# A change to a kernel

A Trainium2 kernel in Tile. Each change is traced through the code before it is run; then its result is given, and at the end why.

## The inputs

From the reference program:

~~~python
D_MODEL = 1024
BATCH = 1
SEQ = 512
DEPTH = 2
GRID_W = 64
CTX_LEN = 256
CHUNK = GRID_W
N_EVEN = (DEPTH + 1) // 2
N_ODD = DEPTH // 2
EPS = 1e-6
GDN_HEADS = 4
GDN_DK = 128
GDN_DV = 128
GDN_QK = GDN_HEADS * GDN_DK
GDN_V = GDN_HEADS * GDN_DV
SHORT_CONV = 3
GLA_HEADS = 4
GLA_DK = 64
GLA_DV = 128
GLA_QK = GLA_HEADS * GLA_DK
GLA_V = GLA_HEADS * GLA_DV
GLA_GATE_RANK = 16
GLA_GATE_TAU = 16.0
AB_SIZES = (GDN_QK, GDN_QK, GDN_V, GDN_V, 2 * GDN_HEADS, 2 * GDN_HEADS, GLA_QK, GLA_QK, GLA_V, GLA_V, 2 * GLA_GATE_RANK)
AB_SPLITS = tuple(sum(AB_SIZES[: i + 1]) for i in range(len(AB_SIZES) - 1))
AB_WIDTH = sum(AB_SIZES)
MIX_WIDTH = GDN_V + GLA_V
HY_ORDER = 2
HY_SHORT = 3
HY_EMB = 33
HY_BANDS = (HY_EMB - 1) // 2
HY_HIDDEN = 64
HY_MIN_DECAY = math.log(1e-2) / 1.5
HY_MAX_DECAY = math.log(1e-2) / 0.3
HY_SHIFT = 0.05
D_FF = -(-8 * D_MODEL // (3 * 256)) * 256
D_FF_2 = 2816
FFN_RES_SCALE = 0.5
RMS_EPS = 1e-6
PLE_DIM = 256
QBLK = 128
A_HEADS = 8
B_HEADS = 8
def setup_inputs(seed=0):
    out = dict(first_inputs(seed))
    for name, value in second_inputs(seed + 1).items():
        if name != "x":
            out[name + "_2"] = value
    return out
def setup_inputs(seed=0):
    import zlib
    import numpy as np
    out = dict(_drawn_inputs(seed))
    spreads = {}
    factors = {'c_ctx': 3.422,
     'norm1_w': 6.455,
     'norm2_w': 6.483,
     'gdn_norm_w': 8.0,
     'gla_gate_b': 8.0,
     'gla_norm_w': 8.0,
     'hy_pos_b1': 3.112,
     'hy_freq': 8.0,
     'ple_norm_2': 200.0,
     'ev_sinks_2': 18.161,
     'ev_cq_norm_2': 8.0,
     'ev_ckv_norm_2': 6.489,
     'ffb_norm_2': 8.0,
     'od_b_f_2': 22.44,
     'od_w_in_2': 5.12,
     'od_w_out_2': 5.211}
    for name, (base, spread) in spreads.items():
        noise = np.random.default_rng([zlib.crc32(name.encode()), seed]).standard_normal(out[name].shape)
        drawn = base * np.exp(spread * noise) if base else spread * noise
        out[name] = jnp.asarray(drawn.astype(out[name].dtype))
    for name, factor in factors.items():
        out[name] = (out[name] * factor).astype(out[name].dtype)
    return out
~~~

## The kernel

This version passes the check below. Parts that the changes do not touch are left out, as marked.

~~~python
import math
from contextlib import ExitStack, contextmanager
import numpy as np
import concourse.bass as bass
import concourse.tile as tile
from concourse import mybir
F32 = mybir.dt.float32
F32R = mybir.dt.float32r
BF16 = mybir.dt.bfloat16
U32 = mybir.dt.uint32
AF = mybir.ActivationFunctionType
ALU = mybir.AluOpType
AX = mybir.AxisListType
PSUM = bass.MemoryType.PSUM
DRAM = bass.MemoryType.DRAM
P = 128
T = 512
TC = 256
# ... lines 19 to 22 left out
CH = 64
TWO_PI = 2.0 * math.pi
MAGIC = 12582912.0
class Net:
    def __init__(self, tc, A, out, ctx):
# ... lines 28 to 30 left out
        self.cp = e(tc.tile_pool(name="cp", bufs=1))
        self.dram = e(tc.tile_pool(name="dr", bufs=1, space=DRAM))
    def pool(self, name, side=None):
        return self.tc.tile_pool(name=name, bufs=1, side=side, reuse_waits="tile")
# ... lines 35 to 40 left out
    def ring(self, raw=4, hi=3, lo=3, side=None):
        old = getattr(self, "wp", None), getattr(self, "wb", None)
# ... lines 43 to 46 left out
    def const(self, name, shape, dtype=F32, pool=None, queue=None):
# ... lines 48 to 50 left out
    def tmp(self, shape=(P, T), dtype=F32, tag="t", bufs=None):
        bufs = self.tn if tag == "t" else bufs
        pool = self.tq if tag in ("rstd", "rq", "rk", "cv2") and self.tq else self.tp
        return pool.tile(list(shape), dtype, name=tag, tag=tag, bufs=bufs)
    @contextmanager
    def psum(self, **tags):
        old = getattr(self, "ps", None), getattr(self, "pb", None)
        with self.tc.tile_pool(name="ps", bufs=1, space=PSUM, reuse_waits="tile") as self.ps:
            self.pb = tags
            yield
        self.ps, self.pb = old
    def pt(self, tag, n=T):
        return self.ps.tile([P, T], F32, name=tag, tag=tag, bufs=self.pb[tag])[:, :n]
# ... lines 64 to 69 left out
    def act(self, out, in_, func, bias=None, scale=None, accum=None):
        kw = {}
        if bias is not None:
            kw["bias"] = bias
        if scale is not None:
            kw["scale"] = scale
        if accum is not None:
            kw["accum_out"] = accum
        return self.nc.scalar.activation(out, in_, func, **kw)
    def explog(self):
        self.tc.keep_in_program_order(self.nc.scalar.preload_act_table_set("natural_log_exp_and_others"))
    def tt(self, out, a, b, op):
        return self.nc.vector.tensor_tensor(out, a, b, op=op)
# ... lines 83 to 88 left out
    def stt(self, out, a, s, b, op0, op1):
        return self.nc.vector.scalar_tensor_tensor(out, a, s, b, op0=op0, op1=op1)
# ... lines 91 to 102 left out
    def raw(self, src, kc, n, tag="wr"):
# ... lines 104 to 107 left out
        for p0, p1, s in src:
# ... lines 109 to 111 left out
        mm = self.nc.tensor.matmul
        mm(ps, lhsT=wh, rhs=xh, start=first, stop=False)
        mm(ps, lhsT=wh, rhs=xl, start=False, stop=False)
        mm(ps, lhsT=wl, rhs=xh, start=False, stop=last)
    def mm(self, ps, lhsT, rhs, start=True, stop=True):
        self.nc.tensor.matmul(ps, lhsT=lhsT, rhs=rhs, start=start, stop=stop)
    def tr(self, ps, in_):
        k = in_.shape[0]
        self.nc.tensor.transpose(ps, in_, self.ident[:k, :k])
# ... lines 121 to 164 left out
        def tile_(tag, shape=(P, T), bufs=2):
# ... lines 166 to 203 left out
    def pieces(self, w, c0, n, kc, k0=0):
        step = 1024 // n
# ... lines 206 to 210 left out
    def acc(self, ps, pcs, u, xh, xl, kc, base=0, tot=None):
# ... lines 212 to 218 left out
        for pc in pcs:
            for u, ps in enumerate(pss):
                self.acc(ps, [pc], u, xh, xl, kc)
    def linear(self, w, c0, ntile, xh, xl, evict, kc=KD):
# ... lines 223 to 234 left out
    def ffn(self, xh, xl, rstd, wg, wu, wd, coef, late=()):
        ev = self.resid(coef)
        late = list(late)
        with self.tc.tile_pool(name="ffn", bufs=1, reuse_waits="tile") as fp:
            hh = fp.tile([P, 12, T], F32R, name="hh")
            hl = fp.tile([P, 12, T], F32R, name="hl")
            for f0, nf in ((0, 12), (12, 10)):
                for j0 in range(0, nf, 2):
# ... lines 243 to 247 left out
                    for u in range(2):
                        pg, pu = pgs[u], pus[u]
# ... lines 250 to 265 left out
                for o in range(0, KD, 2):
                    pa = [self.pmm(), self.pmm()]
                    for k in range(0, nf, 4):
                        m = min(4, nf - k)
                        wh, wl = self.piece(self.w3(wd, o * P, 256, f0 + k, m), m, 256)
                        for u in range(2):
                            self.acc(pa[u], [(0, m, wh, wl)], u, hh[:, k:], hl[:, k:], m, k, nf)
                    for u in range(2):
                        ev(o + u, pa[u])
                    if late:
                        self.mod_cols(*late.pop(0))
    def setup(self):
        nc = self.nc
        self.c2 = self.const("c2", [P, KD, 2], queue=nc.scalar)
        self.ident = self.const("ident", [P, P], queue=nc.scalar)
# ... lines 281 to 286 left out
    def setup_late(self):
# ... lines 288 to 292 left out
        nc.vector.tensor_copy(self.identb, self.ident)
# ... lines 294 to 304 left out
    def mod_block(self, i, nb, tag="sm", rings=("wr",), bufs=None):
        w = self.A["mod_w"][i]
        ps = self.pt(tag)
        for q in range(4):
            if bufs is not None:
# ... lines 310 to 315 left out
        row = self.tmp()
        self.nc.scalar.copy(row, ps)
        p2 = self.pt(tag)
        for j in range(4):
            self.tr(p2[:, j * P:(j + 1) * P], row[:, j * P:(j + 1) * P])
        m = self.modc[i][:, 4 * nb:4 * nb + 4]
        self.nc.vector.tensor_reduce(m, p2.rearrange("p (j k m) -> p j m k", j=4, k=4)[:, :, 0:2], axis=AX.X, op=ALU.add)
        self.tt(m, m, self.modb[:, i, 4 * nb:4 * nb + 4].unsqueeze(2).to_broadcast([P, 4, 2]), ALU.add)
    def mod_cols(self, i, nb, tag="po"):
        w = self.A["mod_w"][i]
        acc = self.tmp(tag="cv", bufs=2)
        for q in range(4):
            r = self.raw(self.w3(w, nb * 512, 512, 2 * q, 2), 2, 512)
            for k in range(2):
# ... lines 330 to 332 left out
                else:
                    self.stt(acc, r[:, k], c, acc, ALU.mult, ALU.add)
# ... lines 335 to 337 left out
        o = slice(4 * nb, 4 * nb + 4)
        self.tt(self.modc[i][:, o, 0], p[:, 0:4], self.modb[:, i, o], ALU.add)
    def modcol(self, i, part, m=0):
        return self.modc[i][:, 8 * part:8 * part + 8, m]
    def gsc(self, i, part, gain, m=0, step=KD):
        t = self.cp.tile([P, KD], F32, name=f"gsc{i}{part}{m}")
        for k in range(0, KD, step):
            s = slice(k, k + step)
            self.stt(t[:, s], self.modcol(i, part, m)[:, s], 1.0, gain[:, s], ALU.add, ALU.mult)
        return t
    def conv(self, ps, n, taps, j, out):
        t = self.tmp(tag="cv", bufs=2)[:, :n]
        self.act(t, ps, AF.Copy, scale=taps[:, j, 1:2])
        t2 = self.tmp(tag="cv2", bufs=1)[:, :n]
        self.stt(t2[:, 1:n], ps[:, 0:n - 1], taps[:, j, 0:1], t[:, 1:n], ALU.mult, ALU.add)
        self.nc.vector.tensor_copy(t2[:, 0:1], t[:, 0:1])
        self.stt(out[:, 0:n - 1], ps[:, 1:n], taps[:, j, 2:3], t2[:, 0:n - 1], ALU.mult, ALU.add)
        self.nc.vector.tensor_copy(out[:, n - 1:n], t2[:, n - 1:n])
    def ab(self, dbg):
        nc, A, tc = self.nc, self.A, self.tc
        wgt = A["ab_w_in"][0]
        zs = self.dram.tile([4, P, T], F32, name="zs")
        self.gd = self.dram.tile([16, T + TC], F32, name="gd")
        outer = ExitStack()
        bp = outer.enter_context(self.pool("abt", "right"))
        cq = outer.enter_context(self.pool("cq", "right"))
        big = lambda name, tag, shape, dtype=F32: cq.tile(list(shape), dtype, name=name, tag=tag, bufs=1)
        right, banks = ExitStack(), ExitStack()
        banks.enter_context(self.psum(mm=2, sm=2, lg=3, lo=1))
        with ExitStack() as left:
            self.ap = right.enter_context(self.pool("abi", "right"))
            right.enter_context(self.temps(5, "right"))
            right.enter_context(self.ring(3, 3, 3, "right"))
            ch = big("ch", "c0", [P, KD, TC], F32R)
            cl = big("cl", "c1", [P, KD, TC], F32R)
# ... lines 373 to 379 stand in the diff
                tab["lk"] = lp.tile([P, 2, T + TC], F32, name="lk")
                self.lmask = lp.tile([P, 2, P], U32, name="lmask")
                tab["gws"] = lp.tile([32, 2, 256], F32, name="gla_gw")
                tab["gwb"] = lp.tile([P, 2, 2], F32, name="gla_gb")
                with self.pool("hyf") as hp:
                    start = self.ab_start(ch, cl, raw, big("rawc", "c2", [P, KD, TC]))
                    next(start)
                    if self.filters:
# ... lines 388 to 393 left out
                    for t, n in ((lreset, "lreset"), (masks, "masks"), (self.lmask, "lmask"), (tab["gws"], "gla_gw"), (tab["gwb"], "gla_gb")):
# ... lines 395 to 403 left out
                with self.pool("abg") as self.up:
                    tab["kT"] = big("kT", "c3", [P, 4, T + TC])
                    tab["vtok"] = big("vtok", "c4", [P, 6, T])
                    tab["ol"] = big("ol", "c2", [P, 4, T])
                    self.ab_in(wgt, xh, xl, ch, cl, lambda: big("qT", "c1", [P, 4, T]))
                    for n in ("kT", "qT", "vtok", "lq", "lk", "lvt", "gs"):
                        self.dbg(dbg, n, tab[n])
            with self.pool("abu") as self.up:
# ... lines 412 to 415 left out
                self.up2 = left.enter_context(self.pool("abu2", "right"))
                self.up3 = left.enter_context(self.pool("abu3", "right"))
# ... lines 418 to 437 left out
        for j0 in range(0, KD, 2):
            pss = [self.pt(t) for t in (("lo", "lg"), ("mm", "mm"), ("lg", "lg"), ("lo", "sm"))[j0 // 2]]
            for k0 in (4, 0):
                wh, wl = self.piece(self.w3(A["ab_w_out"][0], j0 * P, 256, k0, 4), 4, 256)
                for u in range(2):
                    for k in range(4):
                        c = slice(u * P, u * P + P)
# ... lines 445 to 449 left out
        self.ctx.enter_context(self.psum(mm=4, sm=2, po=2))
    def gate(self, pool, o, z, rc, g):
        pb = self.norm_row(pool, rc)
        self.stt(o, o, self.ghn[:, g:g + 1], z, ALU.mult, ALU.mult)
        self.tt(o, o, pb, ALU.mult)
# ... lines 455 to 465 left out
    def norm_cols(self, pool, heads, scale, tag="nc"):
        p = self.psm()
        i = 0
        for o in heads:
            n = o.shape[-1]
# ... lines 471 to 476 left out
        self.act(sd, p[:, :i], AF.Sqrt, bias=self.eps, scale=scale)
# ... lines 478 to 498 left out
        for nb, bufs in blocks:
# ... lines 500 to 530 left out
    def ab_in(self, wgt, xh, xl, ch, cl, make_q):
        nc, A, ap = self.nc, self.A, self.ap
        tab = self.tab
        kT, vtok, lq, lk, lvt, gs, gt, zs = (tab[n] for n in ("kT", "vtok", "lq", "lk", "lvt", "gs", "gt", "zs"))
        taps = ap.tile([P, 12, 3], F32, name="taps")
        nc.sync.dma_start(taps, A["ab_taps"])
        def both(c0, ev, ev_c):
            pcs = self.pieces(wgt, c0, 256, KD)
            for u in range(2):
                if ev_c is not None:
                    ps = self.pmm()[:, :TC]
                    self.acc(ps, pcs, u, ch, cl, KD)
                    ev_c(u, ps)
                ps = self.pmm()
                self.acc(ps, pcs, u, xh, xl, KD)
                ev(u, ps)
# ... lines 547 to 584 left out
        for r0, n, o in ((32, 4, 0), (64, 4, 4), (96, 8, 8)):
            nc.sync.dma_start(self.gd[o:o + n], gs[r0:r0 + n])
        for t in range(6):
            pt = self.psm()[:, :P]
            self.tr(pt, gs[:, t * P:(t + 1) * P])
            nc.scalar.copy(gt[:, t], pt)
        both(2320, lambda u, ps: nc.scalar.copy(lk[:, u, 0:T], ps), lambda u, ps: nc.scalar.copy(lk[:, u, T:T + TC], ps))
        for half in range(2):
            pcs = self.pieces(wgt, 2576 + half * 256, 256, KD)
            for t in (4, 5, 0, 3, 1, 2):
                a_h, a_l, tt0 = (xh, xl, t) if t < 4 else (ch, cl, t - 4)
                s = slice(tt0 * P, tt0 * P + P)
# ... lines 597 to 601 left out
                nc.scalar.copy(lvt[:, t, half * 256:half * 256 + 256], ps)
        zero = self.tmp().rearrange("p (h c) -> p h c", h=4)
        nc.gpsimd.memset(zero, 0.0)
        self.scratch(zero)
        both(2064, lambda u, ps: nc.scalar.mul(lq[:, u], ps, 0.125), None)
        def ev_k(base, dst, tile0, ctx):
            off, n = (T, TC) if ctx else (0, T)
            def ev(u, ps):
                self.conv(ps, n, taps, tile0 + base + u, dst[:, base + u, off:off + n])
            return ev
        def ev_v(base, ctx):
            off, n, t0 = (T, TC, 4) if ctx else (0, T, 0)
            def ev(u, ps):
# ... lines 615 to 618 left out
                for t in range(n // P):
                    self.tr(pt[:, t * P:(t + 1) * P], v[:, t * P:(t + 1) * P])
                nc.scalar.copy(vtok[:, t0:t0 + n // P, h * P:(h + 1) * P], pt.rearrange("p (t e) -> p t e", e=P))
            return ev
        def l2(heads, scale):
            rc = self.norm_cols(self.tp, heads, 1.0)
            if scale != 1.0:
                self.ts(rc, rc, scale, ALU.mult)
            i = 0
            for o in heads:
                m = o.shape[-1] // P
                self.tt(o, o, self.norm_row(self.tp, rc[:, i:i + m]), ALU.mult)
                i += m
        def keys(u0):
            both(512 + u0 * P, ev_k(u0, kT, 4, 0), ev_k(u0, kT, 4, 1))
        def queries(u0):
            if u0 == 0:
                tab["qT"] = make_q()
            both(u0 * P, ev_k(u0, tab["qT"], 0, 0), None)
        def values(u0):
            both(1024 + u0 * P, ev_v(u0, 0), ev_v(u0, 1))
        order = [[4, 5, 0, 1, 2, 3], [5, 4, 3, 2, 1, 0]]
        units = [(d, order[d][k]) for k in range(6) for d in range(2)]
        self.done = [set(), set()]
        self.Sg = [None, None]
        def gla(n):
            for _ in range(n):
                self.gla_unit(*units.pop(0))
# ... lines 647 to 650 left out
        self.act(kT, kT, AF.Silu)
        l2([kT[:, h, a:b] for h in range(4) for a, b in ((0, T), (T, T + TC))], 1.0)
# ... lines 653 to 663 left out
        self.act(tab["qT"], tab["qT"], AF.Silu)
        l2([tab["qT"][:, h] for h in range(4)], 128 ** -0.5)
        self.explog()
        gla(2)
    def ab_z(self, wgt, xh, xl, zol):
        nc, tab = self.nc, self.tab
        zt = []
        def ev_z(j, ps):
            z = self.tmp()
            nc.scalar.copy(z, ps)
            zt.append(z)
        self.linear(wgt, 3088, 4, xh, xl, lambda j, ps: nc.scalar.copy(zol[:, j], ps))
        self.linear(wgt, 1536, 4, xh, xl, ev_z)
        self.act(zol, zol, AF.Silu)
        for j, z in enumerate(zt):
            self.act(z, z, AF.Silu)
            self.ts(z, z, self.ghn[:, 0:1], ALU.mult)
            nc.sync.dma_start(tab["zs"][j], z)
        heads = [tab["ol"][:, h] for h in range(4)]
        rc = self.norm_cols(self.tp, heads, 1.0 / 128)
        for h, o in enumerate(heads):
# ... lines 685 to 691 stand in the diff
        order = [[4, 5, 0, 1, 2, 3], [5, 4, 3, 2, 1, 0]]
        self.steps = [[(d, order[d][2 * k + i]) for i in range(2) for d in range(2)] for k in range(3)]
        self.st = {}
        self.S = [None, None]
        for k in range(2):
            self.prep1(k, 0)
            self.prep1(k, 2)
            self.gdn_solve(k)
    def prep1(self, k, i0):
        for i in (i0, i0 + 1):
            d, t = self.steps[k][i]
            self.st[d, t] = self.gdn_prep1(d, t, k, i)
    def ab_scan(self, k, z=None):
        if k == 0:
# ... lines 706 to 712 stand in the diff
        for i0 in (0, 2):
            for i in (i0, i0 + 1):
                d, t = self.steps[k][i]
                self.gdn_prep2(d, t, k, i, self.st[d, t])
# ... lines 717 to 725 stand in the diff
                    self.gdn_solve(2)
            if k == 2 and i0 == 2:
                for i in range(2, 4):
                    self.merge(self.steps[k][i][1], z)
    def merge(self, t, z):
        nc, u = self.nc, self.gtile
        s = slice(t * P, t * P + P)
        o = self.tab["og"][:, :, s]
        sq = u("om", 2, self.om)
        self.act(sq, o, AF.Square)
        p = self.pt("lg")
        for h in range(4):
            self.mm(p[:, h:h + 1], sq[:, h], self.ones[:, 0:1])
        c = self.up2.tile([P, 2, 4], F32, name="oc", tag="oc", bufs=2)
        self.act(c[:, 0], p[:, 0:4], AF.Sqrt, bias=self.eps, scale=1.0 / P)
        nc.vector.reciprocal(c[:, 1], c[:, 0])
        dg = u("om", 2, self.om)
        self.tt(dg, self.bc4(self.ident), self.bcl(c[:, 1]), ALU.mult)
        pr = self.pt("lg")
        self.mm(pr, self.ones, dg.rearrange("p t n -> p (t n)"))
        y = u("om", 2, self.om)
        self.tt(y, o, self.v4(pr), ALU.mult)
        self.tt(y, y, z[:, :, s], ALU.mult)
        h = self.xh[:, 0:4, s]
# ... lines 750 to 825 stand in the diff
        for i in range(4):
            nc.sync.dma_start(cb[32 * i:32 * i + 32], self.diag(self.dC[4 * k + i]))
        xb = self.up.tile([P, 16, 16], F32, name="xb", tag="xb", bufs=2)
        f = xb.rearrange("p i j -> p (i j)")
        nc.gpsimd.memset(f, 0.0)
        nc.gpsimd.memset(f[:, 0:256:17], 1.0)
        for i in range(1, 16):
            w = self.up.tile([P, 16, 16], F32, name="xw", tag="xw", bufs=1)[:, 0:i, 0:i]
            self.tt(w, xb[:, 0:i, 0:i].rearrange("p l j -> p j l"), cb[:, i, 0:i].unsqueeze(1).to_broadcast([P, i, i]), ALU.mult)
            nc.vector.tensor_reduce(xb[:, i, 0:i], w, axis=AX.X, op=ALU.add, negate=True)
# ... lines 836 to 870 stand in the diff
        self.nq += 1
        W = Y if d == 0 else X
        vb = u("gv", 2, self.up3)
        self.gt(vb, v4(tab["vtok"][:, t]), self.bcl(beta), ALU.mult)
        pkt = v4(self.pt("lg"))
        for h in range(4):
            self.tr(pkt[:, h], tab["kT"][:, h, s])
        kb = u("gv", 2, self.up3)
        self.tt(kb, pkt, self.bcl(r.pop("be")), ALU.mult)
# ... lines 880 to 931 stand in the diff
            self.tt(o, o, po, ALU.add)
        else:
            self.done[g].add(t)
            self.nc.scalar.copy(o, po)
    def gla_unit(self, d, t):
        nc = self.nc
        tab = self.tab
        lq, lk, lvt, gs, gws, gwb = (tab[n] for n in ("lq", "lk", "lvt", "gs", "gws", "gwb"))
        S = self.Sg[d]
        lat = t < 4
        s = slice(t * P, t * P + P)
        def u(tag, bufs=1):
            return self.up.tile([P, 2, P], F32, name=tag, tag=tag, bufs=bufs)
        def two(ps):
            return ps[:, :256].rearrange("p (a n) -> p a n", a=2)
        pg = two(self.pt("lg"))
        for a in range(2):
            self.mm(pg[:, a], gws[:, d, a * P:(a + 1) * P], gs[0:32, s])
        xg = u("la")
        for a in range(2):
            self.act(xg[:, a], pg[:, a], AF.Identity, bias=gwb[:, d, a:a + 1])
# ... lines 953 to 955 left out
        self.act(ex, ab, AF.Exp, scale=-1.0)
# ... lines 957 to 959 left out
        self.stt(la, xg, 0.0, ln, ALU.min, ALU.subtract)
        bc = u("ld", 2)
        f = lambda a: a.rearrange("p a n -> p (a n)")
        if d == 0:
            nc.vector.tensor_tensor_scan(f(bc), self.lreset, f(la), 0.0, ALU.mult, ALU.add)
        else:
            nc.vector.tensor_tensor_scan(f(bc)[:, ::-1], self.lreset, f(la)[:, ::-1], 0.0, ALU.mult, ALU.add)
        b4 = lambda a: a.rearrange("p a (c n) -> p (a c) n", n=64)
        col = lambda i: b4(bc)[:, :, i:i + 1].to_broadcast([P, 4, 64])
        li, ri = (63, 32) if d == 0 else (0, 31)
        d2 = u("lb", 3)
        self.tt(b4(d2), col(li), b4(bc), ALU.subtract)
        gl = self.up.tile([P, 4], F32, name="lgl", tag="lgl", bufs=3)
        self.act(gl, b4(bc)[:, :, li], AF.Exp, scale=1.0 / 16)
        kd = u("lb", 3)
        self.act(kd, d2, AF.Exp, scale=1.0 / 16)
        self.tt(kd, kd, lk[:, :, s], ALU.mult)
        pt = two(self.pt("lg"))
        for a in range(2):
            self.tr(pt[:, a], kd[:, a])
        kdt = u("lkd", 2)
        nc.scalar.copy(kdt, pt)
        po = None
        if lat:
            def wide(src, tag, bufs):
                z = self.up.tile([P, 2, 2, P], F32, name=tag, tag=tag, bufs=bufs)
                for e in range(2):
                    q, o = slice(64 * e, 64 * e + 64), slice(64 - 64 * e, 128 - 64 * e)
# ... lines 988 to 991 left out
            self.tt(b4(d1), b4(bc), col(ri), ALU.subtract)
            eq = u("leq")
            self.act(eq, d1, AF.Exp, scale=1.0 / 16)
            qh = wide(eq, "lqh", 1)
            kh = u("lkh")
            self.act(kh, d1, AF.Exp, scale=-1.0 / 16)
            self.tt(kh, kh, lk[:, :, s], ALU.mult)
            ed = u("leq")
            self.act(ed, bc, AF.Exp, scale=1.0 / 16)
            qd = wide(ed, "lqd", 2)
            pa = self.pt("lg").rearrange("p (e a n) -> p e a n", e=2, a=2)
            for e in range(2):
                for a in range(2):
                    self.mm(pa[:, e, a], kh[:, a], qh[:, e, a])
            at = self.up.tile([P, 4, P], F32, name="lat", tag="lat", bufs=1)
            nc.gpsimd.memset(at, 0.0)
            nc.vector.copy_predicated(at, self.bc4(self.lmask[:, d]), pa.rearrange("p e a n -> p (e a) n"))
            po = self.pt("lo").rearrange("p (a e n) -> p a e n", a=2, e=2)
            for e in range(2):
                for a in range(2):
                    h = 2 * a + e
                    self.mm(po[:, a, e], lvt[:, t, h * P:(h + 1) * P], at[:, 2 * e + a], e == 0 and a == 0, False)
        n = 0
        for j in ((0, 1) if d == 0 else (1, 0)):
            p = slice(64 * j, 64 * j + 64)
            if lat:
                for e in range(2):
                    for a in range(2):
                        self.mm(po[:, a, e, p], S[:, a], qd[:, e, a, p], False, n == 1 and e == 1 and a == 1)
            p2 = two(self.pt("lg"))
            for a in range(2):
                for e in range(2):
                    h = 2 * a + e
                    self.mm(p2[64 * e:64 * e + 64, a], kdt[p, a, 64 * e:64 * e + 64], lvt[p, t, h * P:(h + 1) * P])
            S2 = u("lS", 3)
            if S is None:
                nc.vector.tensor_copy(S2, p2)
            else:
                for a in range(2):
                    self.stt(S2[:, a], S[:, a], gl[:, 2 * a + j:2 * a + j + 1], p2[:, a], ALU.mult, ALU.add)
            S = S2
            n += 1
        self.Sg[d] = S
# ... lines 1035 to 1141 left out
    def hyena(self, dbg):
        nc, A = self.nc, self.A
        res = [self.res[:, k] for k in range(KD)]
        with self.pool("hy") as hp:
# ... lines 1146 to 1150 left out
            W = A["hy_w_in"][0]
# ... lines 1152 to 1210 left out
    def hy_inv(self, n, q, v, g, y2, ih, il):
        nc = self.nc
        yh, yl = y2
        for c in range(2):
            ch = 2 * q + c
            s = slice(c * P, c * P + P)
            po = self.pso().rearrange("p (a n) -> p a n", a=2)
# ... lines 1218 to 1229 left out
    def ffn_mod(self, i):
        A = self.A
# ... lines 1232 to 1240 left out
    def ffn_2(self, i, which, first=None):
        A = self.A
# ... lines 1243 to 1245 left out
        else:
            both = self.cp.tile([P, KD], F32, name="both")
# ... lines 1248 to 1255 left out
    def ple(self, i):
        nc, A = self.nc, self.A
        with self.pool("ple") as pp:
# ... lines 1259 to 1265 left out
            for j0 in range(0, KD, 2):
                pp_ = self.pieces(A["ple_w_proj_2"][i], j0 * P, 256, 2)
                pg_ = self.pieces(A["ple_w_gate_2"][i], j0 * P, 256, KD)
                for u in range(2):
                    pj = self.pmm()
                    self.acc(pj, pp_, u, ph, pl, 2)
                    pg = self.pmm()
# ... lines 1273 to 1288 left out
    def softmax_rows(self, ps, nk, pool, tag="P", bufs=3):
# ... lines 1290 to 1293 left out
        sm = pool.tile([P, 1], F32, name="rs", tag="rs", bufs=4)
# ... lines 1295 to 1299 left out
    def causal_pair(self, qq, kk, kdim, vt, voff, po, pool, bufs=3, pts=3):
# ... lines 1301 to 1324 left out
    def even(self, dbg):
        nc, A = self.nc, self.A
        W = A["ev_w_in_2"][0]
        xh, xl = self.xh, self.xl
        with self.pool("ev") as vp:
# ... lines 1330 to 1353 left out
            with self.pool("att") as ep:
# ... lines 1355 to 1415 left out
                def window(n):
# ... lines 1417 to 1420 left out
                    po = self.pso()
                    gs = slice(0, 64), slice(64, 128)
                    pws = [ep.tile([P, 4, 256], F32, name="pw", tag="pw", bufs=2) for _ in range(2)]
                    for i0 in (0, 2):
# ... lines 1425 to 1430 left out
                        for hf in range(2):
# ... lines 1432 to 1439 left out
                            sm = ep.tile([P, 2], F32, name="sm2", tag="sm2", bufs=4)
# ... lines 1441 to 1465 left out
                for g in range(2):
# ... lines 1467 to 1471 left out
                    for hp in (0, 2):
                        window(2 * g + hp // 2)
                        qq, kk = [], []
                        for hh in (hp, hp + 1):
# ... lines 1476 to 1481 left out
                            sc = 96 ** -0.5
# ... lines 1483 to 1493 left out
                        po = self.pso()
# ... lines 1495 to 1499 left out
                for j0 in range(0, KD, 2):
# ... lines 1501 to 1503 left out
                    p1 = self.piece(self.w3(wo, j0 * P, 256, 4, 4), 4, 256)
# ... lines 1505 to 1508 left out
    def odd(self, dbg):
        nc, A = self.nc, self.A
        W = A["od_w_in_2"][0]
# ... lines 1512 to 1514 left out
        with self.pool("od") as op:
# ... lines 1516 to 1539 left out
            nc.vector.tensor_tensor_scan(cc[:, 0], one, lf, 0.0, ALU.mult, ALU.add)
            self.ts(cc[:, 1], cc[:, 0], -1.0, ALU.mult)
            for g in range(4):
                qs, ks = [], []
                for which, c0, dst in ((0, 0, qs), (1, 1024, ks)):
                    pcs = self.pieces(W, c0 + g * 256, 256, KD)
                    for u in range(2):
                        ps = self.pmm()
                        self.acc(ps, pcs, u, xh, xl, KD)
                        for e in range(2):
                            t = op.tile([66, T], F32, name="qk%d" % which, tag="qk%d" % which, bufs=5)
                            p = slice(64 * e, 64 * e + 64)
                            if which == 0:
                                self.stt(t[0:64], ps[p], 0.125, r[p], ALU.mult, ALU.mult)
# ... lines 1554 to 1561 left out
                            dst.append(t)
                if g % 2 == 0:
                    vt = self.odd_values(op, W, 2048 + g * 256, rc)
                for hh in (0, 2):
                    h = 4 * g + hh
                    po = self.pso()
                    self.causal_pair(qs[hh:hh + 2], ks[hh:hh + 2], 66, vt, (g % 2) * 256 + hh * 64, po, op)
                    self.split(mh[:, h // 2], ml[:, h // 2], po)
            self.linear(A["od_w_out_2"][0], 0, KD, mh, ml, self.resid(1.0))
    def odd_values(self, op, W, c0, rc):
        xh, xl = self.xh, self.xl
        pcs = self.pieces(W, c0, 512, KD)
        vt = op.tile([P, 4, T], F32, name="vt", tag="vt", bufs=1)
        pss = [self.pmm() for _ in range(4)]
        for k0, m, wh, wl in pcs:
            for b in range(4):
                s = slice(b * P, b * P + P)
# ... lines 1579 to 1581 left out
        for b in range(4):
            self.act(vt[:, b], pss[b], AF.Copy, scale=rc[:, b:b + 1])
        return vt
    def run(self, phases, dbg):
# ... lines 1586 to 1594 left out
        else:
            self.setup_late()
            if self.filters:
                with self.pool("hyf") as hp, self.psum(lg=3, lo=1):
                    list(self.hyena_filters(hp, hp, *self.hyena_mlp(hp, self.hyena_consts(hp))))
            if "mod" in phases:
                with self.temps(), self.ring(), self.psum(sm=4):
# ... lines 1602 to 1606 left out
            self.ctx.enter_context(self.psum(mm=4, sm=2, po=2))
            nc.sync.dma_start(self.res, A["res_in"].rearrange("(k p) n -> p k n", p=P))
        fused = "fin1" in phases and "ffa0" in phases
        steps = [("ffn0", "h0b", lambda: self.ffn_mod(0)), ("hy", "h1a", lambda: self.hyena(dbg)),
                 ("ffn1", "h1b", lambda: self.ffn_mod(1)), ("fin1", "x2", lambda: None if fused else self.finish(self.vec[:, 4]))]
        for i in range(2):
            steps += [("ffa%d" % i, "s%da" % i, lambda i=i: self.ffn_2(i, "ffa", self.vec[:, 4] if i == 0 and fused else None)),
# ... lines 1614 to 1616 left out
        for name, d, f in steps:
# ... lines 1618 to 1627 left out
def shape_consts():
    c = {}
    i = np.arange(P)
    c["ident"] = np.eye(P, dtype=np.float32)
    same = (i[:, None] // 64) == (i[None, :] // 64)
    m = np.zeros((5, P, P), np.float32)
    m[0] = same & (i[None, :] < i[:, None])
    for l, b in enumerate((16, 32)):
        same2 = (i[:, None] // (2 * b)) == (i[None, :] // (2 * b))
# ... lines 1637 to 1643 stand in the diff
    c["lreset"] = np.broadcast_to(rs[:256], (P, 256)).copy()
    r = np.zeros((P, 4, P), np.float32)
    for h in range(4):
        r[32 + h, h] = 1
        r[64 + h, h] = 1
        r[100 + h, h] = 1
    c["rowsel"] = r
    hs = np.zeros((P, 8, 8), np.float32)
    for h in range(8):
# ... lines 1653 to 1667 left out
    tt = np.linspace(0.0, 1.0, L, dtype=np.float32)[:, None]
    w = np.float32(2.0 * math.pi / L) * np.arange(L, dtype=np.float32)[:, None]
    f = np.linspace(1e-4, 15, 16, dtype=np.float32)[None, :]
    c["zemb"] = np.ascontiguousarray(np.concatenate([tt, np.cos(f * w), -np.sin(f * w)], -1).astype(np.float32).T)
    mx, mn = math.log(1e-2) / 0.3, math.log(1e-2) / 1.5
    c["deltas"] = np.abs(np.linspace(mn, mx, D, dtype=np.float32))[None]
    c["negt"] = np.ascontiguousarray(-tt[:, 0].reshape(2, P, 2).transpose(1, 2, 0))
# ... lines 1675 to 1692 left out
    c["rope"] = np.concatenate([co, co, -si, si] * 2, 0).astype(np.float32)
    return c
def cols(v):
    v = np.asarray(v)
    n = v.shape[-1] // P
    return np.ascontiguousarray(np.moveaxis(v.reshape(v.shape[:-1] + (n, P)), -1, 0))
def layout(I):
    a = shape_consts()
    f = lambda n: np.asarray(I[n])
    a["x"] = np.ascontiguousarray(f("x")[0].T)
    a["ctx"] = np.ascontiguousarray(f("ctx")[0].T)
    a["c2"] = cols(np.stack([f("c")[0], f("c_ctx")])).transpose(0, 2, 1).copy()
# ... lines 1705 to 1708 left out
    rows = []
    for n, k in names:
        v = f(n)
        rows += [v[i] for i in range(k)] if k else [v]
    a["vec"] = cols(np.stack(rows))
# ... lines 1714 to 1718 left out
    a["ab_taps"] = cols(f("ab_conv_w")[0]).transpose(0, 2, 1).copy()
# ... lines 1720 to 1737 left out
    a["hy_taps"] = cols(f("hy_conv_w")[0]).transpose(0, 2, 1).copy()
# ... lines 1739 to 1748 left out
def kernel(**inputs):
# ... lines 1750 to 1753 left out
    for name, a in layout(inputs).items():
        a = np.ascontiguousarray(a)
        arrays[f"in_{name}"] = a
        A[name] = nc.dram_tensor(f"in_{name}", a.shape, mybir.dt.from_np(a.dtype), kind="ExternalInput").ap()
# ... lines 1758 to 1763 left out
~~~

## The check

Each version is built for the chip and then run in the instruction-level simulator with its race detector on. The run must end, and the outputs must be finite and agree with the reference within bounds. A version can fail by a data race, a semaphore race, a deadlock, NaN or inf, wrong values, a read of memory that it has not written, or a refusal by the build. The simulator fills memory that was never written with NaN and refuses most reads of bytes that still belong to an earlier tile. Tile gives a tile its slot at its first write; tiles of one tag take their slots in the order in which the code first writes them, while other ready work may be reordered; a deadlock over slots is found when the kernel is built. The race detector takes semaphore waits and drains, with what follows from them, as order. Queue order serves between TensorE's matmuls and transposes, except in the row-tile case below; on another engine it does not order a compute instruction's write after an earlier compute instruction's read, whatever the distance. It also counts as data races, when nothing orders them, two engines on one PSUM bank and 32-partition quadrant, reads included; two matmuls from different row tiles of one tiling mode into one bank and quadrant; and two Pool instructions in which different Q7 cores both read or both write the same 16 partitions, the cores being counted from each operand's start partition. A wait on an engine's compute instruction covers its earlier compute instructions. Most reads of SBUF or PSUM bytes last written under another tensor's name are refused, padding included.

## Change 1, to the kernel above

~~~diff
--- before.py
+++ after.py
@@ -373,7 +373,7 @@
             self.tab = tab = dict(zs=zs)
             tab["gt"] = bp.tile([P, 6, P], F32, name="gt")
             tab["gs"] = bp.tile([P, T + TC], F32, name="gs")
-            lreset, masks = bp.tile([P, 256], F32, name="lreset"), bp.tile([P, 5, P], F32, name="masks")
+            lreset, masks = bp.tile([P, 256], F32, name="lreset"), bp.tile([P, 5, CH], F32, name="masks")
             self.lreset, self.masks = lreset, masks
             with self.pool("abl") as lp:
                 raw = lp.tile([P, 6, T], F32, name="raw", tag="lvt"), lp.tile([P, 2, T], F32, name="raw2", tag="lq")
@@ -685,7 +685,7 @@
             self.gate(self.tp, o, zol[:, h], rc[:, 4 * h:4 * h + 4], 1)
         self.explog()
     def bc4(self, ap2):
-        return ap2.unsqueeze(1).to_broadcast([P, 4, P])
+        return ap2.unsqueeze(1).to_broadcast([P, 4, ap2.shape[1]])
     def bcl(self, ap2, n=P):
         return ap2.unsqueeze(2).to_broadcast([ap2.shape[0], ap2.shape[1], n])
     def gdn_front(self):
@@ -706,7 +706,7 @@
             self.qz = []
             for l in range(2):
                 for e in range(2):
-                    q = self.up3.tile([P, 4, P], F32, name="qz%d%d" % (l, e))
+                    q = self.up3.tile([P, 4, CH], F32, name="qz%d%d" % (l, e))
                     self.nc.gpsimd.memset(q, 0.0)
                     self.qz.append(q)
             self.nq = 0
@@ -717,9 +717,7 @@
             if k == 2 and i0 == 2:
                 for i in range(2):
                     self.merge(self.steps[k][i][1], z)
-            for i in (i0, i0 + 1):
-                d, t = self.steps[k][i]
-                self.gdn_scan(d, t, self.st.pop((d, t)))
+            self.gdn_scan([self.steps[k][i] + (self.st.pop(self.steps[k][i]),) for i in (i0, i0 + 1)])
             if k == 0:
                 self.prep1(2, i0)
                 if i0 == 2:
@@ -750,76 +748,90 @@
         nc.scalar.copy(h, y)
         self.tt(self.xl[:, 0:4, s], y, h.bitcast(F32), ALU.subtract)
     def scratch(self, zero):
-        self.dC = [self.dram.tile([4, 16512], F32, name=f"dC{i}") for i in range(12)]
-        self.dX = [self.dram.tile([4, 16512], F32, name=f"dX{i}") for i in range(12)]
+        self.dC = [self.dram.tile([8, 4160], F32, name=f"dC{i}") for i in range(12)]
+        self.dX = [self.dram.tile([8, 4160], F32, name=f"dX{i}") for i in range(12)]
         for t in self.dX:
-            self.nc.sync.dma_start(self.whole(t), zero)
-    def gtile(self, tag, bufs, pool=None):
-        return (self.up2 if pool is None else pool).tile([P, 4, P], F32, name=tag, tag=tag, bufs=bufs)
+            self.move(t, zero[:, :, :CH], True)
+    def gtile(self, tag, bufs, pool=None, n=P):
+        return (self.up2 if pool is None else pool).tile([P, 4, n], F32, name=tag, tag=tag, bufs=bufs)
     def v4(self, a):
         return a.rearrange("p (h c) -> p h c", h=4)
+    def cut(self, t, c):
+        return t[CH * c:CH * c + CH]
+    def rows(self, dst, i, s):
+        for c in range(2):
+            self.nc.sync.dma_start(self.cut(dst, c), self.gd[i:i + 4, s.start + CH * c:s.start + CH * c + CH].partition_broadcast(CH))
     def gdn_prep1(self, d, t, k, i):
         nc, v4 = self.nc, self.v4
         keep = self.up if k < 2 else self.up2
-        def u(tag, bufs, pool=self.up):
-            return self.gtile(tag, bufs, pool)
+        def u(tag, bufs, pool=self.up, n=CH):
+            return self.gtile(tag, bufs, pool, n)
         tab = self.tab
         kT, qT, gs, gt = tab["kT"], tab["qT"], tab["gs"], tab["gt"]
         lat = t < 4
         s = slice(t * P, t * P + P)
+        sc = [slice(t * P + CH * c, t * P + CH * c + CH) for c in range(2)]
         r0 = 32 + 32 * d
         gcc = gt[:, t, r0:r0 + 4]
         beta = gt[:, t, 96 + 4 * d:100 + 4 * d]
         r = {}
-        pg = u("gg", 3)
-        nc.sync.dma_start(pg, self.gd[4 * d:4 * d + 4, s].partition_broadcast(P))
+        pc = u("gg", 3)
+        self.rows(pc, 4 * d, s)
         dif = u("ga", 2)
-        self.tt(dif, self.bcl(gcc), pg, ALU.subtract)
+        self.tt(dif, self.bcl(gcc, CH), pc, ALU.subtract)
         l0, l1 = (63, 127) if d == 0 else (0, 64)
         gl = r["gl"] = keep.tile([P, 4, 2], F32, name="gl", tag="gl", bufs=8)
+        pg = u("gE", 4, keep, P) if lat else u("gF", 2, self.up, P)
+        nc.sync.dma_start(pg, self.gd[4 * d:4 * d + 4, s].partition_broadcast(P))
         self.act(gl, pg[:, :, l0:l1 + 1:64], AF.Exp)
         wk = r["wk"] = keep.tile([P, 4], F32, name="wk", tag="wk", bufs=8)
-        self.tt(wk[0:64], pg[0:64, :, l0], gcc[0:64], ALU.subtract)
-        self.tt(wk[64:128], pg[64:128, :, l1], gcc[64:128], ALU.subtract)
+        self.tt(wk, pc[:, :, l0], gcc, ALU.subtract)
         self.act(wk, wk, AF.Exp)
         be = r["be"] = keep.tile([P, 4], F32, name="be", tag="be", bufs=8)
         self.act(be, gcc, AF.Exp)
         self.tt(be, be, beta, ALU.mult)
         if lat:
-            E = r["E"] = u("gE", 4, keep)
+            E = r["E"] = pg
             self.act(E, pg, AF.Exp)
         ab = u("gb", 2)
         self.act(ab, dif, AF.Abs)
         Da = u("ga", 2)
         self.act(Da, ab, AF.Exp, scale=-1.0)
-        pk = v4(self.pt("lg"))
+        pk = v4(self.pt("lg", 256))
         for h in range(4):
-            self.mm(pk[:, h], kT[:, h, s], kT[:, h, s])
+            for c in range(2):
+                self.mm(self.cut(pk, c)[:, h], kT[:, h, sc[c]], kT[:, h, sc[c]])
         c1 = u("gb", 2)
         self.gt(c1, Da, self.bc4(self.masks[:, 0]), ALU.mult)
         C = r["C"] = u("gC", 8 if k < 2 else 4, keep)
         self.tt(C, c1, pk, ALU.mult)
         if d == 0:
-            self.tt(C, C, self.bcl(beta), ALU.mult)
+            self.tt(C, C, self.bcl(beta, CH), ALU.mult)
         else:
             pb = u("gg", 3)
-            nc.sync.dma_start(pb, self.gd[12:16, s].partition_broadcast(P))
+            self.rows(pb, 12, s)
             self.tt(C, C, pb, ALU.mult)
-        nc.sync.dma_start(self.whole(self.dC[4 * k + i]), C)
+        self.move(self.dC[4 * k + i], C, True)
         if lat:
             self.gt(r["E"], r["E"], qT[:, :, s], ALU.mult)
-            pa = v4(self.pt("lg"))
+            pa = v4(self.pt("lg", 256))
             for h in range(4):
-                self.mm(pa[:, h], kT[:, h, s], qT[:, h, s])
+                for c in range(2):
+                    self.mm(self.cut(pa, c)[:, h], kT[:, h, sc[c]], qT[:, h, sc[c]])
             a1 = u("gb", 2)
             self.gt(a1, Da, self.bc4(self.masks[:, 3 + d]), ALU.mult)
             at = r["at"] = u("gat", 4, keep)
             self.tt(at, a1, pa, ALU.mult)
         return r
-    def whole(self, t):
-        return t[:, :16384].rearrange("h (p c) -> p h c", c=P)
+    def move(self, t, sb, out):
+        v = t[:, :4096].rearrange("(h a) (p c) -> a p h c", a=2, c=CH)
+        for c in range(2):
+            if out:
+                self.nc.sync.dma_start(v[c], self.cut(sb, c))
+            else:
+                self.nc.sync.dma_start(self.cut(sb, c), v[c])
     def diag(self, t):
-        return t.rearrange("h (b r) -> (h b) r", r=2064)[:, :2048].rearrange("b (i c) -> b i c", c=P)[:, :, 0:16]
+        return t.rearrange("x (b r) -> (x b) r", r=1040)[:, :1024].rearrange("b (i c) -> b i c", c=CH)[:, :, 0:16]
     def gdn_solve(self, k):
         nc = self.nc
         cb = self.up.tile([P, 16, 16], F32, name="cb", tag="cb", bufs=2)
@@ -836,35 +848,39 @@
         for i in range(4):
             nc.sync.dma_start(self.diag(self.dX[4 * k + i]), xb[32 * i:32 * i + 32])
     def gdn_prep2(self, d, t, k, i, r):
-        nc, v4, u = self.nc, self.v4, self.gtile
+        nc, v4, cut = self.nc, self.v4, self.cut
+        def u(tag, bufs, pool=None, n=P):
+            return self.gtile(tag, bufs, pool, n)
         tab = self.tab
         s = slice(t * P, t * P + P)
         beta = tab["gt"][:, t, 96 + 4 * d:100 + 4 * d]
-        X = u("gX", 3, self.up3)
-        nc.sync.dma_start(X, self.whole(self.dX[4 * k + i]))
+        X = u("gX", 3, self.up3, CH)
+        self.move(self.dX[4 * k + i], X, False)
         C = r.pop("C")
-        pt = v4(self.pt("lg"))
+        def both(ps, lhsT, rhs):
+            for h in range(4):
+                for c in range(2):
+                    self.mm(cut(ps, c)[:, h], cut(lhsT, c)[:, h], cut(rhs, c)[:, h])
+        pt = v4(self.pt("lg", 256))
         for h in range(4):
-            self.tr(pt[:, h], X[:, h])
-        Y = u("gY", 3, self.up3)
+            for c in range(2):
+                self.mm(cut(pt, c)[:, h], cut(X, c)[:, h], cut(self.ident, c)[:, CH * c:CH * c + CH])
+        Y = u("gY", 3, self.up3, CH)
         nc.scalar.copy(Y, pt)
         for l in range(2):
             b = 16 << l
             part = lambda t, e: t.rearrange("p h (m e c) -> p h m e c", e=2, c=b)[:, :, :, e]
-            half = lambda ps: ps[:, :256].rearrange("p (h m c) -> p h m c", h=4, c=b)
+            half = lambda ps: ps[:, :128].rearrange("p (h m c) -> p h m c", h=4, c=b)
             pq = half(self.pt("lg"))
-            for h in range(4):
-                self.mm(pq[:, h], C[:, h], part(Y, 1)[:, h])
+            both(pq, C, part(Y, 1))
             Q = self.qz[2 * l + self.nq % 2]
             self.tt(part(Q, 1), pq, part(self.bc4(self.masks[:, 1 + l]), 1), ALU.mult)
             if l == 0 or d == 1:
                 px = half(self.pt("lg"))
-                for h in range(4):
-                    self.mm(px[:, h], Q[:, h], part(X, 0)[:, h])
+                both(px, Q, part(X, 0))
             if l == 0 or d == 0:
                 py = half(self.pt("lg"))
-                for h in range(4):
-                    self.mm(py[:, h], X[:, h], part(Q, 1)[:, h])
+                both(py, X, part(Q, 1))
                 self.tt(part(Y, 1), part(Y, 1), py, ALU.subtract)
             if l == 0 or d == 1:
                 self.tt(part(X, 0), part(X, 0), px, ALU.subtract)
@@ -880,52 +896,59 @@
         kd = r["kd"] = u("gkd", 3)
         self.tt(kd, pkt, self.bcl(r.pop("wk")), ALU.mult)
         pu = v4(self.pt("lg"))
-        for h in range(4):
-            self.mm(pu[:, h], W[:, h], vb[:, h])
+        both(pu, W, vb)
         u0 = r["u0"] = u("gu0", 3)
         nc.scalar.copy(u0, pu)
         pc = v4(self.pt("lg"))
         for h in range(4):
-            self.mm(pc[:, h], kb[:, h], W[:, h])
+            for c in range(2):
+                self.mm(pc[:, h, CH * c:CH * c + CH], cut(kb, c)[:, h], cut(W, c)[:, h], h + c == 0, h + c == 4)
         kc = r["kc"] = u("gkc", 3)
         nc.scalar.copy(kc, pc)
-    def gdn_scan(self, d, t, r):
+    def gdn_scan(self, units):
         nc, v4, u = self.nc, self.v4, self.gtile
-        lat = t < 4
-        s = slice(t * P, t * P + P)
-        S = self.S[d]
-        u0, kc, kd, gl = r["u0"], r["kc"], r["kd"], r["gl"]
-        uu = u("guu", 2)
-        po = v4(self.pt("mm")) if lat else None
-        first = True
-        for j in ((0, 1) if d == 0 else (1, 0)):
-            p = slice(64 * j, 64 * j + 64)
-            if S is None:
-                nc.vector.tensor_copy(uu[p], u0[p])
+        lat = units[0][1] < 4
+        uu = [u("guu", 2) for _ in units]
+        po = [v4(self.pt("mm")) if lat else None for _ in units]
+        first = [True, True]
+        for step in range(2):
+            js = [step if d == 0 else 1 - step for d, t, r in units]
+            ps = [slice(CH * j, CH * j + CH) for j in js]
+            old = [self.S[d] for d, t, r in units]
+            if old[0] is None:
+                for x, (d, t, r) in enumerate(units):
+                    nc.vector.tensor_copy(uu[x][ps[x]], r["u0"][ps[x]])
             else:
-                p1 = v4(self.pt("sm"))
+                p1 = [v4(self.pt("sm")) for _ in units]
                 for h in range(4):
-                    self.mm(p1[p, h], kc[:, h, p], S[:, h])
-                self.tt(uu[p], u0[p], p1[p], ALU.subtract)
-            p2 = v4(self.pt("sm"))
+                    for x, (d, t, r) in enumerate(units):
+                        self.mm(p1[x][ps[x], h], r["kc"][:, h, ps[x]], old[x][:, h])
+                for x, (d, t, r) in enumerate(units):
+                    self.tt(uu[x][ps[x]], r["u0"][ps[x]], p1[x][ps[x]], ALU.subtract)
+            p2 = [v4(self.pt("sm")) for _ in units]
             for h in range(4):
-                self.mm(p2[:, h], kd[p, h], uu[p, h])
-            if lat:
+                for x, (d, t, r) in enumerate(units):
+                    self.mm(p2[x][:, h], r["kd"][ps[x], h], uu[x][ps[x], h])
+            for x, (d, t, r) in enumerate(units):
+                if lat:
+                    for h in range(4):
+                        self.mm(po[x][:, h, ps[x]], old[x][:, h], r["E"][:, h, ps[x]], first[x], False)
+                        first[x] = False
+                S2 = u("gS", 4)
+                if old[x] is None:
+                    nc.vector.tensor_copy(S2, p2[x])
+                else:
+                    Sg = u("gSg", 2)
+                    for h in range(4):
+                        self.act(Sg[:, h], old[x][:, h], AF.Copy, scale=r["gl"][:, h, js[x]:js[x] + 1])
+                    self.tt(S2, Sg, p2[x], ALU.add)
+                self.S[d] = S2
+        if lat:
+            for x, (d, t, r) in enumerate(units):
                 for h in range(4):
-                    self.mm(po[:, h, p], S[:, h], r["E"][:, h, p], first, False)
-                    first = False
-            S2 = u("gS", 3)
-            if S is None:
-                nc.vector.tensor_copy(S2, p2)
-            else:
-                for h in range(4):
-                    self.stt(S2[:, h], S[:, h], gl[:, h, j:j + 1], p2[:, h], ALU.mult, ALU.add)
-            S = S2
-        self.S[d] = S
-        if lat:
-            for h in range(4):
-                self.mm(po[:, h], uu[:, h], r["at"][:, h], False, h == 3)
-            self.add_out(0, t, po)
+                    for c in range(2):
+                        self.mm(po[x][:, h, CH * c:CH * c + CH], self.cut(uu[x], c)[:, h], self.cut(r["at"], c)[:, h], False, h + c == 4)
+                self.add_out(0, t, po[x])
     def add_out(self, g, t, po):
         o = self.tab["og" if g == 0 else "ol"][:, :, t * P:t * P + P]
         if t in self.done[g]:
@@ -1637,7 +1660,7 @@
         m[1 + l] = (same2 & ((i[:, None] // b) % 2 == 1) & ((i[None, :] // b) % 2 == 0)).T
     m[3] = same & (i[:, None] <= i[None, :])
     m[4] = same & (i[:, None] >= i[None, :])
-    c["masks"] = np.ascontiguousarray(m.transpose(1, 0, 2))
+    c["masks"] = np.ascontiguousarray(np.concatenate([m[:, :64, :64], m[:, 64:, 64:]], 1).transpose(1, 0, 2))
     c["lmask"] = np.ascontiguousarray(np.stack([m[3], m[4]], 1)).astype(np.uint32)
     rs = np.ones(768, np.float32)
     rs[0::64] = 0
~~~

### Trace

1. Hunks in order.
- `masks` shrinks to [P,5,64]; `bc4` takes its width from the operand; `qz` becomes [P,4,64].
- `ab_scan` passes two units to one `gdn_scan`.
- `dC`/`dX` become [8,4160]; new `cut`, `rows`, `move`; `diag` uses r=1040.
- `gdn_prep1`: tiles 64 wide, new tag "gF", `pg` doubles as `E`; `pk`, `pa` are written per 64-partition half ("lg").
- `gdn_prep2`: `both` issues K=64 matmuls; `pt` is formed by a matmul against an identity block; `pc` is written per column half by K=64 matmuls.
- `gdn_scan`: units interleaved, "gS" bufs 4, new "gSg", final `at` matmuls split by c into `po` ("mm").
- The host `masks` keeps the two diagonal 64-blocks.

2. DRAM layout. Row x = 2h+a of `dC` holds a 64×64 matrix in 4096 of 4160 floats. `move` maps `v[c]` [64,4,64] to partitions 64c..64c+63, which is consistent. In `diag`, 4160 = 4×1040 and 1040 = 16×64+16, so block b starts at (16b,16b). Eight rows × 4 blocks give 32 blocks, matching `cb[32*i:32*i+32]`. The last block starts at 3120; row i=15 spans 3120+960 = 4080 to 4095, inside the written 4096. `scratch` zeroes the first 4096 floats of every `dX` row through `zero[:, :, :CH]`, so the off-diagonal reads by `move(..., False)` find zeros under that name.

3. Gates in `gdn_prep1`. `rows(pc, 4*d, s)` puts `gd[4d+h, chunk c]` on partitions 64c..64c+63. `dif` is gcc minus the same chunk's row, the diagonal block of the old `dif`.
- d=0: `l0`=63, so `pc[:, :, 63]` is token 63 for the lower half and token 127 for the upper half, the old l0 and l1.
- d=1: `l0`=0 gives tokens 0 and 64.

`gl` reads `pg` before `self.act(E, pg, AF.Exp)` overwrites it in place; both touch one tile, whose read-then-write dependency Tile tracks. "gE" keeps bufs 4 with one tile per latent unit. For context units "gF" is read only by `gl` and frees at once. "gg" holds `pc` and `pb`, at most 2 per unit out of 3 slots, each released inside the unit.

4. `pk` and `pa`. `kT[:, h, sc[c]]` has K=128 from partition 0 and M=64. Output c=0 goes to partitions 0-63, c=1 to 64-127. These are column tiles of one row tile on disjoint quadrants. The Trainium skill, "PSUM — Partial Sum Buffer", allows different column tiles into one bank on disjoint partitions and forbids different row tiles at the same time. Each matmul has start=True, stop=True, which clears bits but not data, and nothing accumulates, so the four heads coexist. Values: pk[64c+p, h, j] = k_p·k_j within chunk c, which matches the cut mask.

5. `pt` and `both` in `gdn_prep2`. For c=0 the operands start at partition 0 (K=64) and the output is on quadrants 0-1. For c=1 the operands start at partition 64 and the output is on quadrants 2-3. Two row tiles write one bank, but never the same quadrant, so the bank-and-quadrant rule is not met. `cut(ident,1)[:, 64:128]` is a 64×64 identity, so `pt` is Xᵀ per chunk.

Shapes:
- l=0: b=16, part(Y,1)[:, h] is [64,2,16], and `half` of 128 columns gives h=4, m=2, c=16.
- l=1: b=32, m=1.
- `px`: lhsT `Q` is 64 wide, fully memset; M=64.
- `pu`: lhsT `W` [64,64], rhs `vb` [64,128], output [64,128] per half.

A reused "lg" slot passes through the VectorE or ScalarE reader of the earlier tile, which waited for those matmuls, and the new tile waits on its release.

6. `pc` in `gdn_prep2`:
`self.mm(pc[:, h, CH * c:CH * c + CH], cut(kb, c)[:, h], cut(W, c)[:, h], h + c == 0, h + c == 4)`.
Here lhsT `cut(kb,c)[:, h]` is [64,128], so M=128 and the output covers all 128 partitions.
- h=0, c=0: rows 0-63, tile (0,0), size 64×128, columns 0-63 of the bank, quadrants 0-3, start=True.
- h=0, c=1: rows 64-127, tile (64,0), the same size, columns 64-127 of the same bank, quadrants 0-3.
- h=1, c=0 returns to row tile 0 at columns 128-191; the last, h=3, c=1, is row tile 64 at columns 448-511.

Is anything placed between c=0 and c=1? Both are consecutive TensorE instructions into one tile `pc`, one bank. All operands, `kb` and `W`, are complete before either, so neither matmul depends on another engine's work that follows the other. Tile gives two TensorE instructions on one bank queue order only, which does not serve across row tiles of one tiling mode that share a quadrant. Disjoint columns do not help: the same PSUM page asks for guarding by bank × quadrant, not by address, and reports error 1004 for such pairs at four or more fp32 columns per matmul. These write 64. This is exactly the case the check counts as a data race.

7. The flags of `pc` alone are sound. The first matmul clears the bits of the bank on all quadrants, and the seven others write fresh columns and overwrite. `h + c == 4` holds only at h=3, c=1, the last one.

8. `gdn_scan`. The units of one call are (0,t) and (1,t'), both context or both latent: steps[0] gives (4,5),(5,4),(0,3),(1,2) and so on, so `lat` from units[0] holds for both.
- `p1[x]` and `p2[x]` are separate "sm" tiles. In `p2`, unit 0 and unit 1 use opposite row tiles (js = 0,1, then 1,0) but two live tiles, so two banks.
- "sm" has 2 slots: both `p1` free after their subtractions, then both `p2` take them, with no cycle.
- "gS" needs old[0], old[1] and two new tiles, 4 of 4.
- "mm" holds both `po`, 2 of 2; other "mm" users lie in lines left out.
- `Sg` plus `p2` equals the old S·gl + p2, with `scale` a [P,1] SBUF pointer.

9. The final `po` matmuls: lhsT `cut(uu[x], c)[:, h]` is [64,128], so M=128 on all quadrants. c=0 uses row tile 0, c=1 row tile 64, back to back into the one bank of `po[x]`. This is a second pair of the kind in step 6, met later, at the first latent scan.

10. Space: most GDN tiles halve; "gF" adds 4 KiB to `up`, "gS" and "gSg" add 6 KiB to `up2`, against savings in "gC" and "gat". The pool totals cannot be formed from the printed lines.

11. Weighing. Layout, gates, flags and slot counts close, so a build refusal or deadlock is possible only through unseen totals. The `pc` pair of step 6 is unordered on every schedule and is met in the first `gdn_prep2` call (k=0, i=0, h=0). The `po` pair of step 9 follows it. The version is expected to build and to fail on a PSUM row-tile data race.

Verdict before the run: it fails with a data race (chance of passing: 5 in 100).

### Result

The version failed with a data race.

~~~text
PsumBankConflict: PSUM bank conflict (core 0): PE WRITE(lg_4525) and the earlier PE WRITE(lg_4525) both use PSUM bank 6, partitions 0-31, and nothing orders them: the earlier instruction is PE instruction #2030 and engine PE is only synchronized with PE instructions through #2021. PSUM collision: two Tensor Engine matmuls from different row tiles (stationary operands at SBUF partitions 0 and 64, tiling mode 64x128) write the same PSUM bank quadrant (partitions 0-127 and 0-127) without ordering. The PE array runs different row tiles of one tiling mode concurrently; on trn2 this is NRT error 1004 (PSUM_COLLISION) at 4 or more fp32 columns per matmul and silently wrong sums at 1-2 columns.
Prior Instruction I-4526 :  PE Matmult wait:S[DVE_49]>=650 out=[dt.float32@lg_4525_set:[[512, 128], [1, 64]]] in=[dt.float32@gY_4451_set:[[256, 64], [1, 64]], dt.float32@gv_4510_set:[[512, 64], [1, 128]]] start_tensor_calc=True stop_tensor_calc=False tile_size=(64, 128) tile_position=(0, 0) 
Current Instruction I-4527 :  PE Matmult out=[dt.float32@lg_4525_set+64:[[512, 128], [1, 64]]] in=[dt.float32@gY_4451_set+16384:[[256, 64], [1, 64]], dt.float32@gv_4510_set+32768:[[512, 64], [1, 128]]] start_tensor_calc=False stop_tensor_calc=False tile_size=(64, 128) tile_position=(64, 0) 
~~~

## Trying a fix

Step 6 found this fault: `lg_4525` is `pc`, and I-4526 and I-4527 are its h=0 matmuls with c=0 and c=1, at tile positions (0, 0) and (64, 0), nothing ordering #2030 before the second. Step 9's `po` pair is the same slip and is mended too.

~~~diff
--- before.py
+++ after.py
@@ -821,6 +821,8 @@
             a1 = u("gb", 2)
             self.gt(a1, Da, self.bc4(self.masks[:, 3 + d]), ALU.mult)
-            at = r["at"] = u("gat", 4, keep)
-            self.tt(at, a1, pa, ALU.mult)
+            at = r["at"] = u("gat", 4, keep, P)
+            nc.gpsimd.memset(at, 0.0)
+            for c in range(2):
+                self.tt(self.cut(at, c)[:, :, CH * c:CH * c + CH], self.cut(a1, c), self.cut(pa, c), ALU.mult)
         return r
     def move(self, t, sb, out):
@@ -900,10 +902,10 @@
         u0 = r["u0"] = u("gu0", 3)
         nc.scalar.copy(u0, pu)
-        pc = v4(self.pt("lg"))
-        for h in range(4):
-            for c in range(2):
-                self.mm(pc[:, h, CH * c:CH * c + CH], cut(kb, c)[:, h], cut(W, c)[:, h], h + c == 0, h + c == 4)
         kc = r["kc"] = u("gkc", 3)
-        nc.scalar.copy(kc, pc)
+        for c in range(2):
+            pc = v4(self.pt("lg", 256))
+            for h in range(4):
+                self.mm(pc[:, h], cut(kb, c)[:, h], cut(W, c)[:, h], h == 0, h == 3)
+            nc.scalar.copy(kc[:, :, CH * c:CH * c + CH], pc)
     def gdn_scan(self, units):
         nc, v4, u = self.nc, self.v4, self.gtile
@@ -947,6 +949,5 @@
             for x, (d, t, r) in enumerate(units):
                 for h in range(4):
-                    for c in range(2):
-                        self.mm(po[x][:, h, CH * c:CH * c + CH], self.cut(uu[x], c)[:, h], self.cut(r["at"], c)[:, h], False, h + c == 4)
+                    self.mm(po[x][:, h], uu[x][:, h], r["at"][:, h], False, h == 3)
                 self.add_out(0, t, po[x])
     def add_out(self, g, t, po):
~~~

Each `pc` now takes one row tile in its own "lg" bank, two of three slots. The `po` products contract all 128 rows against a block-diagonal `at` with zeroed off-diagonal blocks, so no row tiles remain there. "gat" regains 4 KiB in each of `up` and `up2`, less than the change saved over `up`, `up2` and `up3` together, though pool totals are unseen. Later scans have not yet run, so a hidden fault is the main risk. Chance of passing: 77 in 100.

The patched version passed the check.

The run confirms that the patched version builds and ends with right values and no reported race; it was not run on a chip. The patch cures the fault: `pc` has one bank per row tile, and `po` has no row-tile pair left. It gives up the 64-wide "gat" and the K=64 split of the last `po` matmuls, and adds a memset, narrower multiplies and a second copy. The `po` hunk was not tested alone.

## Why change 1 failed

The rule comes from the message and from the Trainium skill, "PSUM — Partial Sum Buffer": different row tiles of one tiling mode may not write one bank × quadrant together, disjoint columns do not help, and software must order them. Before the change, `self.mm(pc[:, h], kb[:, h], W[:, h])` and the same form for `po` contracted all 128 rows in one row tile. Each half writes 64 fp32 columns, so a chip would be expected to raise error 1004 too (not run on one).

The trace in hindsight. Step 6 decided it, with the right pair.

Step 8 slips: "steps[0] gives (4,5),(5,4),(0,3),(1,2)". `steps[0]` holds four units, giving (4,5),(5,4); (0,3),(1,2) come from `steps[1]`. The conclusion on `lat` still holds.

Step 8 also slips in saying that the other "mm" users lie in lines left out: `ab` prints one, the `("mm", "mm")` pair of its output loop. Step 10 could not form the totals; the failing version built, and so did the patched version with its wider "gat", which settles both the slot and the space doubt. Step 9's `po` pair was never reached by a run; the patched version removes it. Step 11's "first `gdn_prep2` call" is likely: `gY` fixes d=0, not k or i.

To carry over. When a change splits a K=128 matmul into K=64 halves whose operands start at partitions 0 and 64, write down each half's output bank and quadrants. Halves that share a quadrant of one PSUM tile can collide, even at disjoint columns, when nothing but queue order stands between them, while halves on disjoint quadrants or in separate live tiles do not.
